# A change to a kernel

A Trainium2 kernel in raw Bass. Each change is traced through the code before it is run; then its result is given, and at the end why.

## The inputs

From the reference program:

~~~python
D_MODEL = 2048
BATCH = 1
SEQ = 512
DEPTH = 2
GRID_W = 64
CTX_LEN = 256
HEAD_DIM = 128
N_Q_HEADS = 12
N_KV_HEADS = 4
GQA_GROUP = N_Q_HEADS // N_KV_HEADS
WINDOW = 128
BLOCK = WINDOW
ATTN_WIDTH = N_Q_HEADS * HEAD_DIM
KV_WIDTH = N_KV_HEADS * HEAD_DIM
FOURIER_WIDTH = D_MODEL - ATTN_WIDTH
FOURIER_GROUPS = 4
FOURIER_GROUP_DIM = FOURIER_WIDTH // FOURIER_GROUPS
MIX0_WIDTH = ATTN_WIDTH + FOURIER_WIDTH
SPLIT0 = (ATTN_WIDTH, ATTN_WIDTH + KV_WIDTH, ATTN_WIDTH + 2 * KV_WIDTH,
          ATTN_WIDTH + 2 * KV_WIDTH + FOURIER_WIDTH)
IN0_WIDTH = ATTN_WIDTH + 2 * KV_WIDTH + FOURIER_WIDTH + MIX0_WIDTH
POOL_WINDOWS = (2, 4, 8, 16)
POOL_GROUPS = len(POOL_WINDOWS)
POOL_WIDTH = D_MODEL
POOL_GROUP_DIM = POOL_WIDTH // POOL_GROUPS
IN1_WIDTH = 2 * POOL_WIDTH
ROPE_BASE = 10000.0
ROPE_PAIRS_PER_AXIS = HEAD_DIM // 4
RMS_EPS = 1e-6
kernel_name = "hybrid_swa_fourier_pool_prefix_dit"
_drawn_inputs = setup_inputs
def setup_inputs(seed: int = 0) -> dict:
    key = jax.random.key(seed)
    ks = jax.random.split(key, 20)
    D = D_MODEL
    nrm = jax.random.normal
    f32 = jnp.float32
    return {
        "x": nrm(ks[0], (BATCH, SEQ, D), f32),
        "c": nrm(ks[1], (BATCH, D), f32),
        "ctx": nrm(ks[2], (BATCH, CTX_LEN, D), f32),
        "c_ctx": nrm(ks[3], (D,), f32),
        "l0_norm": 1.0 + 0.1 * nrm(ks[4], (D,), f32),
        "l0_w_mod": nrm(ks[5], (D, 3 * D), f32) * (0.5 * D ** -0.5),
        "l0_b_mod": 0.02 * nrm(ks[6], (3 * D,), f32),
        "l0_w_in": nrm(ks[7], (D, IN0_WIDTH), f32) * D ** -0.5,
        "l0_sink": nrm(ks[8], (N_Q_HEADS,), f32),
        "l0_w_f": nrm(ks[9], (FOURIER_GROUPS, FOURIER_GROUP_DIM, FOURIER_GROUP_DIM), f32) * FOURIER_GROUP_DIM ** -0.5,
        "l0_w_out": nrm(ks[10], (MIX0_WIDTH, D), f32) * MIX0_WIDTH ** -0.5,
        "l1_norm": 1.0 + 0.1 * nrm(ks[11], (D,), f32),
        "l1_w_mod": nrm(ks[12], (D, 3 * D), f32) * (0.5 * D ** -0.5),
        "l1_b_mod": 0.02 * nrm(ks[13], (3 * D,), f32),
        "l1_w_in": nrm(ks[14], (D, IN1_WIDTH), f32) * D ** -0.5,
        "l1_w_grp": nrm(ks[15], (POOL_GROUPS, POOL_GROUP_DIM, POOL_GROUP_DIM), f32) * POOL_GROUP_DIM ** -0.5,
        "l1_scale": 1.0 + 0.1 * nrm(ks[16], (POOL_WIDTH,), f32),
        "l1_w_out": nrm(ks[17], (POOL_WIDTH, D), f32) * POOL_WIDTH ** -0.5,
        "final_norm": 1.0 + 0.1 * nrm(ks[18], (D,), f32),
    }
def setup_inputs(seed=0):
    import zlib
    import numpy as np
    out = dict(_drawn_inputs(seed))
    spreads = {}
    factors = {'ctx': 4.68,
     'l0_norm': 4.558,
     'l0_b_mod': 7.149,
     'l0_sink': 8.0,
     'l1_b_mod': 4.23,
     'l1_scale': 15.145,
     'l1_norm': 3.361}
    for name, (base, spread) in spreads.items():
        noise = np.random.default_rng([zlib.crc32(name.encode()), seed]).standard_normal(out[name].shape)
        drawn = base * np.exp(spread * noise) if base else spread * noise
        out[name] = __import__('jax').numpy.asarray(drawn.astype(out[name].dtype))
    for name, factor in factors.items():
        out[name] = (out[name] * factor).astype(out[name].dtype)
    return out
~~~

## The kernel

This version passes the check below. Parts that the changes do not touch are left out, as marked.

~~~python
from contextlib import ExitStack
import numpy as np
import concourse.bass as bass
from concourse import mybir
P = 128
D = 2048
SEQ = 512
CTX = 256
KT = D // P
GROUP = 4
COLS = GROUP * P
HALVES = KT // 2
HEADS, KV_HEADS = 12, 4
GQA = HEADS // KV_HEADS
BLOCKS = SEQ // P
CTX_TILES = CTX // P
STEPS = BLOCKS * GQA
FG = 4
POOL_WINDOWS = (16, 8, 4, 2)
PAD = 8
WIDE = SEQ + 2 * PAD
SCALE = float(P) ** -0.5
EPS = 1e-6
MASKED = -1.0e30
RAW_SLOTS = 4
# ... lines 26 to 34 stand in the diff
POOL_BANKS = (UPPER, LOWER, UPPER, LOWER)
M_V, M_F, M_Q, M_Z, M_O, M_U, M_O1, M_END = starts(1, 1, 3, 4, 4, 1, 2)
H_X, H_MIX0, H_L1, H_MIX1 = starts(2 * KT, KT, KT)
# ... lines 38 to 42 left out
V_C, V_BM0, V_BMB, V_G0, V_G1, V_GF, V_LS, V_SINK, V_ID, V_END = starts(
    2 * KT, 4 * KT, 4 * KT, KT, KT, KT, KT, HEADS, 2)
# ... lines 45 to 52 left out
        self.eng, self.sem, self.base, self.n = eng, sem, 0, 0
    def link(self, ins):
        self.n += 1
        ins.then_inc(self.sem, 1)
        self.eng.wait_ge(self.sem, self.base + self.n)
    def loop(self, i, per, first=0):
        self.before, self.per = self.n, per
# ... lines 60 to 65 left out
def score_width(k):
    first, end = block_tiles(k // GQA)
    return (end - first) * P + CTX + 1
# ... lines 69 to 84 stand in the diff
            return scope.enter_context(nc.sbuf_tensor(name, shape, dt))
        def sem(name):
            return whole.enter_context(nc.semaphore(name))
        raw = sb("raw", [P, RAW_SLOTS, 2, COLS], F32)
        w_hi = sb("w_hi", [P, 2, 2, COLS], F32R)
        w_lo = sb("w_lo", [P, 2, 2, COLS], F32R)
        h_hi = sb("h_hi", [P, KT, SEQ], F32R)
        h_lo = sb("h_lo", [P, KT, SEQ], F32R)
        main = sb("main", [P, KT, SEQ], F32)
        tmp = sb("tmp", [P, 2, WIDE], F32)
        scratch = sb("scratch", [P, SEQ], F32)
# ... lines 96 to 103 stand in the diff
        modv = sb("modv", [P, 4, KT], F32)
        gain = sb("gain", [P, 3, KT], F32)
        edges = sb("edges", [P, GROUP, 2, PAD], F32)
        stat = sb("stat", [P, 4, 2], F32)
        zbias = sb("zbias", [P, 2, GROUP], F32)
        modchunk = sb("modchunk", [P, 2, D // 2], F32)
        cond_row = sb("cond_row", [P, D], F32)
        rope = sb("rope", [P, 2, SEQ], F32)
# ... lines 112 to 118 left out
                hc_hi = sb("hc_hi", [P, KT, CTX], F32R, z)
                hc_lo = sb("hc_lo", [P, KT, CTX], F32R, z)
# ... lines 121 to 134 left out
                v_hi = sb("v_hi", [P, BLOCKS + CTX_TILES, P], F32R, z)
# ... lines 136 to 143 left out
        def kv_part(at, shape):
            n = int(np.prod(shape))
            view = kvmem[:, at:at + n]
            return view if len(shape) == 1 else view.rearrange("p (a b) -> p a b", a=shape[0])
        k_keys, k_values, k_kc, k_vc, k_rope, _ = starts(*[n * KV_HEADS for n in (SEQ, SEQ, CTX, CTX)], 2 * SEQ)
        keys = kv_part(k_keys, [KV_HEADS, SEQ])
        values = kv_part(k_values, [BLOCKS, KV_HEADS * P])
        keys_c = kv_part(k_kc, [KV_HEADS, CTX])
        values_c = kv_part(k_vc, [CTX_TILES, KV_HEADS * P])
        probs_cols = 5 * P + 1
# ... lines 154 to 159 stand in the diff
        rstd_c = kv_part(k_kc + SEQ, [CTX])
        mod_rows = kvmem[:, k_vc:k_vc + COLS]
        cond_cols = kv_part(k_vc + COLS, [KT, 32])
# ... lines 163 to 172 stand in the diff
            tiles, j = score_width(k) // P, k % GQA
            return (dst[:, 0:tiles, j * P:(j + 1) * P],
                    ps_flat[:, 6 * 512:6 * 512 + tiles * P].rearrange("p (t q) -> p t q", q=P))
# ... lines 176 to 188 stand in the diff
        cond_row_landed, cond_row_tanh = sem("cond_row_landed"), sem("cond_row_tanh")
        cond_row_ready = sem("cond_row_ready")
        squared, sq_summed, sq_added = sem("squared"), sem("sq_summed"), sem("sq_added")
        ssum_done, var_ready, rstd_ready = sem("ssum_done"), sem("var_ready"), sem("rstd_ready")
        hi_ready, lo_ready, weights_used = sem("hi_ready"), sem("lo_ready"), sem("weights_used")
        tile_ready, split_hi, split_done = sem("tile_ready"), sem("split_hi"), sem("split_done")
        bank_done, bank_free = sem("bank_done"), sem("bank_free")
        cbank_done, cbank_free = sem("cbank_done"), sem("cbank_free")
# ... lines 197 to 201 left out
        scores_done, negmax_ready = sem("scores_done"), sem("negmax_ready")
# ... lines 203 to 210 left out
        z_ready = sem("z_ready")
        tok_summed, tok_ready, root_ready = sem("tok_summed"), sem("tok_ready"), sem("root_ready")
# ... lines 213 to 233 stand in the diff
            sp.wait_ge(stored, 16 * (KT - len(LATE_POOL_TILES)))
        @block.gpsimd
# ... lines 236 to 247 stand in the diff
                for j in range(2):
                    pool.wait_ge(acc_step, q * 2 + (j - 1))
                    load(modb[q * 2 + j], j)
            for k, t in enumerate(LATE_POOL_TILES):
# ... lines 252 to 254 left out
                nc.gpsimd.tensor_tensor(main[:, t], main[:, t], rstd[:], ALU.mult).then_inc(pool_out, 1)
                pool.wait_ge(pool_out, k + 1)
                pool.dma_start(outT[t], main[:, t]).then_inc(pool_stored, 16)
            pool.wait_ge(pool_stored, 16 * len(LATE_POOL_TILES))
# ... lines 259 to 275 stand in the diff
            def split(index, x, dst, bias=None):
                act.wait_ge(tile_ready, index + 1 - (KT if index >= H_L1 else 0))
                if bias is None:
                    ins = nc.scalar.copy(dst, x)
                else:
                    ins = nc.scalar.activation(dst, x, ACT.Identity, bias=bias)
                ins.then_inc(split_hi, 1)
            def group(n, b, evac=None, ctx_banks=None, side=None, grp=0):
                for s in range(HALVES - 1):
                    hi(n, s + 2, grp=grp)
                    if side:
                        side(s)
                if evac:
                    for m in range(GROUP):
                        act.wait_ge(bank_done, b * GROUP + m + 1)
                        nc.scalar.copy(evac(m), ps[:, BANKS[b][m]]).then_inc(bank_free, 1)
                else:
                    act.wait_ge(bank_done, (b + 1) * GROUP)
                if ctx_banks:
# ... lines 295 to 339 stand in the diff
                    act.wait_ge(roped, free)
                act.wait_ge(bank_free, b * GROUP + k % GROUP + 1)
# ... lines 342 to 352 left out
            def piece(dst, src):
                nc.scalar.activation(dst, src, ACT.Identity).then_inc(piece_hi, 1)
            def keys_and_first_queries(i):
# ... lines 356 to 362 stand in the diff
            act.dma_start(dft_tok[:], dft_tok_in).then_inc(fft_landed, 16)
            def copy_mixers(s):
# ... lines 365 to 394 left out
            def tanh_bank(b, ready, m):
                act.wait_ge(bank_done, b * GROUP + (m + 1))
                act.wait_ge(tile_ready, ready + (m - 1))
                nc.scalar.activation(tmp[:, m % 2, 0:SEQ], ps[:, m], ACT.Tanh, scale=0.5).then_inc(tanh_done, 1)
            def residual_squares(b, added, t0):
                for m in range(GROUP):
                    act.wait_ge(bank_free, b * GROUP + (m + 1))
                    act.wait_ge(sq_added, added + (m + 1))
# ... lines 403 to 414 stand in the diff
                        if last and 2 * s < EARLY:
                            split(H_MIX0 + 2 * s, main[:, 2 * s], h_hi[:, 2 * s])
                            split(H_MIX0 + 2 * s + 1, main[:, 2 * s + 1], h_hi[:, 2 * s + 1])
# ... lines 418 to 530 left out
            nc.scalar.copy(rstd[:], ps[:, ROOT_BANKS[1]]).then_inc(root_copied, 1)
        @block.vector
        def _(dve):
            chain = Chain(dve, own)
# ... lines 535 to 541 stand in the diff
                dve.wait_ge(chunk_landed[half], (cg * GROUP + (j // 2 + 1)) * 16)
                nc.vector.tensor_tensor_reduce(
                    out=modchunk[:, half], in0=modchunk[:, half], in1=cond_row[:, half * (D // 2):(half + 1) * (D // 2)],
                    scale=0.5, scalar=0.0, op0=ALU.mult, op1=ALU.add,
                    accum_out=modacc[:, half, j // 2:j // 2 + 1]).then_inc(acc_step, 1)
# ... lines 547 to 565 left out
            def variance(k, sums, dst, n):
                if k > 2:
                    dve.wait_ge(ssum_done, k - 2)
                if k > 1:
                    dve.wait_ge(var_ready, k - 1)
                chain.link(nc.vector.tensor_scalar(scratch[:, 0:n], sums, 1.0 / D, EPS, ALU.mult, ALU.add))
                nc.vector.reciprocal(dst, scratch[:, 0:n]).then_inc(var_ready, 1)
            def normed(x, dst, g, r):
                nc.vector.scalar_tensor_tensor(out=dst, in0=x, scalar=g, in1=r, op0=ALU.mult,
                                               op1=ALU.mult).then_inc(tile_ready, 1)
            def split(index, x, hi_part, dst, shift=None):
                dve.wait_ge(split_hi, index + 1)
                h = hi_part.bitcast(F32)
                if shift is None:
                    ins = nc.vector.tensor_tensor(dst, x, h, ALU.subtract)
                else:
                    ins = nc.vector.scalar_tensor_tensor(out=dst, in0=x, scalar=shift, in1=h, op0=ALU.add,
                                                         op1=ALU.subtract)
                ins.then_inc(split_done, 1)
# ... lines 585 to 614 left out
            def gate_mix(b, done, t0, buf):
                for m in range(GROUP):
                    dve.wait_ge(tanh_done, done + (m + 1))
                    t = tmp[:, m % 2, 0:SEQ]
                    nc.vector.scalar_tensor_tensor(out=t, in0=t, scalar=1.0, in1=ps[:, m], op0=ALU.add,
                                                   op1=ALU.mult).then_inc(bank_free, 1)
                    dve.wait_ge(bank_free, b * GROUP + (m + 1))
                    nc.vector.scalar_tensor_tensor(out=buf[:, t0 + m], in0=buf[:, t0 + m], scalar=0.5, in1=t,
# ... lines 623 to 630 stand in the diff
                                                      op0=ALU.add, op1=ALU.mult))
            chain.link(nc.vector.tensor_scalar(cond[:], cond[:], 0.5, None, ALU.mult))
            nc.vector.tensor_copy(cond_cols[:, :, 0:2], cond[:]).then_inc(cond_ready, 1)
# ... lines 634 to 665 stand in the diff
                    nc.vector.tensor_copy(keys_c[:, m], ps[:, 4 + m // 2, (m % 2) * CTX:(m % 2 + 1) * CTX]
                                          ).then_inc(cbank_free, 1)
            def finish_values():
                for m in range(CTX_TILES):
                    dve.wait_ge(cbank_done, GROUP + m + 1)
# ... lines 671 to 677 left out
            def fourier_beside(s):
# ... lines 679 to 682 left out
                if 0 <= g < FG:
                    dve.wait_ge(odd_ready, g + 1)
# ... lines 685 to 693 stand in the diff
            fold(0)
            fold(1)
            group(G_Q, M_Q, side=fourier_beside)
            group(G_Q + 1, M_Q + 1, side=rotate_beside(GROUP, lambda m: main[:, GROUP + m]))
            def piece(count, dst, src, hi_part):
                dve.wait_ge(piece_hi, count)
                nc.vector.tensor_tensor(dst, src, hi_part.bitcast(F32), ALU.subtract).then_inc(piece_ready, 1)
# ... lines 701 to 709 left out
            def attention(i, first=False, last=False):
                for k in range(STEPS + 2):
                    par = k % 2
                    if k in BLOCK_SLOTS:
                        n = BLOCK_SLOTS.index(k)
                        dve.wait_ge(pv_done, i * BLOCKS + (n + 1))
                        nc.vector.tensor_scalar(main[:, bass.ds(i * GQA + FG, GQA), n * P:(n + 1) * P],
                                                ps[:, 7, P:512].rearrange("p (j q) -> p j q", j=GQA),
                                                1.0, None, ALU.mult).then_inc(y_done, 1)
                    if k < STEPS:
                        width = score_width(k)
                        dve.wait_ge(scores_done, i * STEPS + (k + 1))
                        chain.link(nc.vector.tensor_reduce(stat[:, 0, par:par + 1], ps_flat[:, S_END - width:S_END],
# ... lines 723 to 729 stand in the diff
                        s = UNIT_SLOTS.index(k)
                        lo(i + G_Z, s + 2)
# ... lines 732 to 842 left out
            for i in range(1, GROUP):
                group(G_U + i, None, lambda: normed_banks(i), side=pool_beside(i - 1))
            def bias_job(g, j):
                for r in range(2):
# ... lines 847 to 853 stand in the diff
                        ins = nc.vector.scalar_tensor_tensor(out=bias_acc[g % 2], in0=raw[:, j % RAW_SLOTS, r],
                                                             scalar=shift, in1=bias_acc[g % 2],
                                                             op0=ALU.mult, op1=ALU.add)
# ... lines 857 to 928 left out
        def _(pe):
            def mm(out, lhsT, rhs, start, stop):
                return nc.tensor.matmul(out, lhsT, rhs, start=start, stop=stop, skip_group_check=True)
# ... lines 932 to 935 left out
            def unit_bank(s, m, bank):
                for r in range(2):
                    kt, cols = 2 * s + r, slice(m * P, (m + 1) * P)
                    ins = three(ps[:, bank], w_hi[:, s % 2, r, cols], w_lo[:, s % 2, r, cols],
                                h_hi[:, kt], h_lo[:, kt], kt == 0, kt == KT - 1)
                return ins
            def context_bank(s, m):
                for r in range(2):
                    kt, cols = 2 * s + r, slice(m * P, (m + 1) * P)
                    ins = three(ps[:, 4 + m // 2, (m % 2) * CTX:(m % 2 + 1) * CTX], w_hi[:, s % 2, r, cols],
                                w_lo[:, s % 2, r, cols], hc_hi[:, kt], hc_lo[:, kt], kt == 0 and m % 2 == 0, kt == KT - 1)
                return ins
# ... lines 948 to 961 left out
            def group(n, b, split_base=None, beside=None):
                for s in range(HALVES):
                    if split_base is not None:
                        pe.wait_ge(split_done, split_base + 2 * s + 2)
                    if s == 0:
                        pe.wait_ge(bank_free, (b - 1) * GROUP)
                    for m in range(GROUP):
# ... lines 969 to 1017 stand in the diff
                    if s == 0 and m >= 2:
                        pe.wait_ge(cbank_free, 2 * m - 2)
                    ins = token_bank(s, m, BANKS[B_V][m])
# ... lines 1021 to 1076 left out
            def scores(i, k):
# ... lines 1078 to 1084 left out
                at, window, past = 512 - (end - first) * P, slice(first * P, end * P), slice(SEQ, SEQ + CTX)
                three(ps[:, 4, at:512], qh, ql, k_hi[:, window], k_lo[:, window], True, False)
                if n > first:
                    mm(ps[:, 4, at:at + P], identb, masks[:, 0], False, False)
                if end > n + 1:
# ... lines 1090 to 1097 stand in the diff
                    pe.wait_ge(y_done, i * BLOCKS + k // GQA)
# ... lines 1099 to 1215 left out
def stream(w, col_groups):
    parts = [w[:, g * COLS:(g + 1) * COLS].reshape(-1, 2, P, COLS).transpose(0, 2, 1, 3).reshape(-1, P, 2 * COLS)
             for g in col_groups]
    return np.concatenate(parts)
# ... lines 1220 to 1224 left out
    pairs = P // 4
# ... lines 1226 to 1244 left out
    edges = np.ones((GROUP, 2, PAD))
    for g, w in enumerate(POOL_WINDOWS):
        for e, first in enumerate((0, SEQ - PAD)):
# ... lines 1248 to 1256 left out
def layouts(x, c, ctx, c_ctx, l0_norm, l0_w_mod, l0_b_mod, l0_w_in, l0_sink, l0_w_f, l0_w_out,
# ... lines 1258 to 1261 left out
    out0 = stream(l0_w_out.reshape(KT, P, D)[mixed].reshape(D, D), range(4))
    down = range(GROUP - 1, -1, -1)
    in1 = stream(l1_w_in, down)
    grp = np.concatenate([stream(l1_w_grp[g], [0]) for g in down])
    gate1 = stream(l1_w_in, [GROUP + g for g in down])
# ... lines 1267 to 1274 stand in the diff
        per_partition(l0_norm), per_partition(l1_norm), per_partition(final_norm), per_partition(l1_scale.reshape(GROUP, D // GROUP)[list(down)].reshape(D)), sink,
# ... lines 1276 to 1285 stand in the diff
    import concourse.bacc as bacc
# ... lines 1287 to 1290 left out
    for name, a in {**layouts(**{k: np.asarray(v) for k, v in inputs.items()}), **constants()}.items():
        arrays[f"in_{name}"] = np.ascontiguousarray(a)
        args.append(nc.dram_tensor(f"in_{name}", a.shape, mybir.dt.from_np(a.dtype), kind="ExternalInput").ap())
# ... lines 1294 to 1297 left out
~~~

## The check

Each version is built for the chip and then run in the instruction-level simulator with its race detector on. The run must end, and the outputs must be finite and agree with the reference within bounds. A version can fail by a data race, a semaphore race, a deadlock, NaN or inf, wrong values, a read of memory that it has not written, or a refusal by the build. The simulator fills memory that was never written with NaN and refuses most reads of bytes that still belong to an earlier tile.

## Change 1, to the kernel above

~~~diff
--- before.py
+++ after.py
@@ -26,9 +26,11 @@
 def starts(*sizes):
     return np.cumsum((0,) + sizes).tolist()
 G_K, G_V, G_F, G_Q, G_Z, G_O, G_U, G_GRP, G_Z1, G_O1, G_END = starts(1, 1, 1, 3, 4, 4, 4, 1, 4, 4)
-MODS = 8
-MOD_UNITS = MODS * HALVES
-MOD_ROUNDS = MOD_UNITS // RAW_SLOTS
+PAIRS = KT // 2
+BATCHES = PAIRS * GROUP
+BATCH_SLOTS = 3
+RAW_LANDINGS = len(range(0, BATCHES, BATCH_SLOTS))
+assert RAW_LANDINGS == len(range(1, BATCHES, BATCH_SLOTS))
 B_K, B_V, B_F, B_Q, B_Z, B_O, B_U, B_Z1, B_O1 = starts(1, 1, 1, 3, 4, 4, 4, 4)
 LOWER, UPPER = (0, 1, 2, 3), (4, 5, 6, 7)
 BANKS = ([LOWER, (6, 7, 4, 5), (2, 3, 0, 1), UPPER, LOWER, UPPER] + [LOWER] * 4 + [UPPER, LOWER] * 8)
@@ -69,16 +71,24 @@
 UNIT_SLOTS = (2, 4, 6, 8, 10, 12, 13)
 QUERY_SLOTS = (1, 4, 7)
 JOB_SLOTS = (1, 3, 5, 7, 9, 11, 12, 13)
-BANK_STEPS = (2,) * STEPS + (4, 4)
+BANK_STEPS = (4,) + (2,) * (STEPS - 1) + (3, 3)
 BLOCK_SLOTS = (4, 7, 10, 13)
 LATE_POOL_TILES = (0, 1, 2, 3)
 MIXER_SLOT, FFT_SLOT = 5, 1
+def opening_steps():
+    def lagging(first, lag):
+        return [min(max(0, -(-3 * (t + 1 - first) // 2)), max(0, t + 1 - lag)) for t in range(BATCHES)]
+    x, c = [0] + lagging(10, 6) + [28, 32], [0] + lagging(13, 8) + [28, 32]
+    return [(range(x[t], x[t + 1]), range(c[t], c[t + 1])) for t in range(BATCHES + 2)]
+OPENING = opening_steps()
+TURN_STEPS = [max(4 * p + 5, 7) for p in range(PAIRS)]
+SUM_X_STEP, SUM_C_STEP = 7, 12
 BIAS_BANKS = (0, 4)
 HALF = SEQ // 2
 EVEN_TILES, ODD_TILES = 3, 2
 EVEN_COLS, ODD_COLS = HALF + 1, HALF - 1
 TURN_COLS = EVEN_TILES * EVEN_COLS + ODD_TILES * ODD_COLS
-def build(nc, weights, modb, cond_in, xT, ctxT, vectors, wf, ident_in, identb_in, masks_in, rope_in, dft_tok_in,
+def build(nc, mod0, weights, modb, cond_in, xT, ctxT, vectors, wf, ident_in, identb_in, masks_in, rope_in, dft_tok_in,
           dft_ch_in, edges_in, outT):
     with ExitStack() as whole:
         def sb(name, shape, dt, scope=whole):
@@ -96,8 +106,8 @@
         vec = sb("vec", [P, V_END], F32)
         ones_r = sb("ones_r", [P, P], F32R)
         ones = ones_r[:].bitcast(F32)
-        sink_hi = sb("sink_hi", [P, HEADS, 2], F32R)
-        sink_lo = sb("sink_lo", [P, HEADS, 2], F32R)
+        sink_rows = sb("sink_rows", [P, HEADS, 2], F32R)
+        sink_high = sb("sink_high", [P, HEADS], F32R)
         cond = sb("cond", [P, KT, 2], F32)
         cond_t = sb("cond_t", [P, KT, 2], F32)
         mod0_v = sb("mod0_v", [P, 2, KT, 2], F32)
@@ -154,6 +164,7 @@
         probs = [kv_part(k_rope, [probs_cols]), tmp[:].rearrange("p a n -> p (a n)")[:, 0:probs_cols]]
         ident = kv_part(k_rope + 5 * P + 2, [P])
         identb = kv_part(k_rope + 6 * P + 2, [P // 2]).bitcast(BF16)
+        key_raw = kv_part(k_rope, [2, COLS])
         masks = kv_part(k_rope + 6 * P + 2 + P // 2, [P]).bitcast(BF16).rearrange("p (a n) -> p a n", a=2)
         ctx_t = kv_part(k_keys, [KT, CTX])
         rstd_x = kv_part(k_kc, [SEQ])
@@ -163,10 +174,12 @@
         ssum = ubuf[:, 0, 0:SEQ]
         ps = whole.enter_context(nc.psum_tensor("ps", [P, 8, 512], F32))
         ps_flat = ps[:].rearrange("p b n -> p (b n)")
-        MOD_BANK, TOK_BANK, ROOT_BANKS = 4, 4, (5, 6)
+        ROW_BANKS, TOK_BANK, ROOT_BANKS = (6, 7), 4, (5, 6)
         bias_acc = [ubuf[:, 1, 0:SEQ], ubuf[:, 2, 0:SEQ]]
         zbuf = [ubuf[:, 0, 0:SEQ], ubuf[:, 3, 0:SEQ]]
-        row_tanh = modchunk[:].rearrange("p a n -> p (a n)")
+        row_tanh = tmp[:].rearrange("p a n -> p (a n)")[:, 0:D // 2]
+        mod_units = [raw[:, j] for j in range(RAW_SLOTS)] + [
+            modchunk[:, j].rearrange("p (a n) -> p a n", a=2) for j in range(2)]
         last_squares = [tmp[:, 0, 0:SEQ], tmp[:, 1, 0:SEQ], scratch[:], ubuf[:, 1, 0:SEQ]]
         root_rows, eye = ubuf[:, 2, 0:SEQ], ubuf[:, 3, 0:P]
         def turned_tiles(k, dst):
@@ -176,13 +189,15 @@
         S_END = 6 * 512 - 256 + 1
         raw_landed = [sem(f"raw_landed{i}") for i in range(RAW_SLOTS)]
         chunk_landed = [sem(f"chunk_landed{i}") for i in range(2)]
-        x_landed = sem("x_landed")
+        batch_landed = [sem(f"batch_landed{i}") for i in range(2)]
+        key_landed = sem("key_landed")
+        x_landed = [sem(f"x_landed{i}") for i in range(4)]
         res_landed = sem("res_landed")
         ctx_landed, vec_landed, rope_landed = sem("ctx_landed"), sem("vec_landed"), sem("rope_landed")
         fft_landed, attn_landed, stored = sem("fft_landed"), sem("attn_landed"), sem("stored")
         ones_ready, own = sem("ones_ready"), sem("own")
         cond_tanh, cond_ready = sem("cond_tanh"), sem("cond_ready")
-        mod_used = sem("mod_used")
+        mod_used, mod0_ready, tokens_summed = sem("mod_used"), sem("mod0_ready"), sem("tokens_summed")
         sinks_ready, sinks_hi_ready = sem("sinks_ready"), sem("sinks_hi_ready")
         rows_ready, rows_turned = sem("rows_ready"), sem("rows_turned")
         acc_step, modv_ready = sem("acc_step"), sem("modv_ready")
@@ -213,21 +228,29 @@
         root_spread, root_copied, eye_landed = sem("root_spread"), sem("root_copied"), sem("eye_landed")
         gained, out_ready, pool_out = sem("gained"), sem("out_ready"), sem("pool_out")
         pool_stored = sem("pool_stored")
+        def squares_added(index):
+            return index if index < KT else index - 1
         block = whole.enter_context(nc.Block())
         @block.sync
         def _(sp):
             def load(src, slot):
                 sp.dma_start(raw[:, slot].rearrange("p a n -> p (a n)"), src).then_inc(raw_landed[slot], 16)
+            def load_batch(k):
+                for r in range(2):
+                    slot = 2 * (k % BATCH_SLOTS) + r
+                    landed = raw_landed[slot] if slot < RAW_SLOTS else batch_landed[slot - RAW_SLOTS]
+                    sp.dma_start(mod_units[slot].rearrange("p a n -> p (a n)"), mod0[2 * k + r]).then_inc(landed, 16)
+            for k in range(BATCHES):
+                if k >= BATCH_SLOTS:
+                    sp.wait_ge(mod_used, k + 1 - BATCH_SLOTS)
+                load_batch(k)
             for j in range(RAW_SLOTS):
-                load(weights[j], j)
-            with sp.Fori(1, MOD_ROUNDS + 1) as q:
+                sp.wait_ge(mod_used, BATCHES - 1 + j // 2)
+                load(weights[HALVES + j], j)
+            with sp.Fori(1, (G_END - 1) * HALVES // RAW_SLOTS) as q:
                 for j in range(RAW_SLOTS):
-                    sp.wait_ge(mod_used, q * RAW_SLOTS + (j + 1 - RAW_SLOTS))
-                    load(weights[q * RAW_SLOTS + j], j)
-            with sp.Fori(1, G_END * HALVES // RAW_SLOTS) as q:
-                for j in range(RAW_SLOTS):
-                    sp.wait_ge(lo_ready, q * RAW_SLOTS + (j + 1 - RAW_SLOTS))
-                    load(weights[q * RAW_SLOTS + (j + MOD_UNITS)], j)
+                    sp.wait_ge(lo_ready, q * RAW_SLOTS + (HALVES + j + 1 - RAW_SLOTS))
+                    load(weights[q * RAW_SLOTS + (HALVES + j)], j)
             for t in range(len(LATE_POOL_TILES), KT):
                 sp.wait_ge(out_ready, t + 1 - len(LATE_POOL_TILES))
                 sp.dma_start(outT[t], main[:, t]).then_inc(stored, 16)
@@ -236,12 +259,24 @@
         def _(pool):
             def load(src, slot):
                 pool.dma_start(modchunk[:, slot], src).then_inc(chunk_landed[slot], 16)
+            for q in range(4):
+                pool.dma_start(main[:, 4 * q:4 * q + 4].rearrange("p t n -> p (t n)"), xT[q]).then_inc(x_landed[q], 16)
+            pool.dma_start(ctx_t.rearrange("p t n -> p (t n)"), ctxT).then_inc(ctx_landed, 16)
+            def load_keys(u):
+                if u:
+                    pool.wait_ge(lo_ready, u)
+                pool.dma_start(key_raw.rearrange("p a n -> p (a n)"), weights[u]).then_inc(key_landed, 16)
+            load_keys(0)
             pool.dma_start(cond_row[:], cond_in).then_inc(cond_row_landed, 16)
+            for u in range(1, HALVES):
+                load_keys(u)
+            pool.dma_start(rope[:], rope_in).then_inc(rope_landed, 16)
+            pool.dma_start(edges[:], edges_in).then_inc(rope_landed, 16)
+            pool.wait_ge(lo_ready, HALVES)
             pool.dma_start(ident, ident_in).then_inc(attn_landed, 16)
             pool.dma_start(identb, identb_in).then_inc(attn_landed, 16)
             pool.dma_start(masks, masks_in).then_inc(attn_landed, 16)
-            pool.wait_ge(cond_row_ready, 1)
-            pool.wait_ge(mod_used, MOD_UNITS)
+            pool.wait_ge(mod_used, BATCHES)
             for j in range(2):
                 load(modb[j], j)
             with pool.Fori(1, M_END * HALVES // 2) as q:
@@ -259,17 +294,25 @@
         @block.scalar
         def _(act):
             def hi(n, j, grp=0, free=True):
-                slot = j % RAW_SLOTS
-                act.wait_ge(raw_landed[slot], (n * 2 + (j // RAW_SLOTS + 1 + MOD_ROUNDS)) * 16)
+                if isinstance(n, int) and n == G_K and j < HALVES:
+                    act.wait_ge(key_landed, (j + 1) * 16)
+                    src = key_raw
+                else:
+                    act.wait_ge(raw_landed[j % RAW_SLOTS], (n * 2 + (j // RAW_SLOTS - 1 + RAW_LANDINGS)) * 16)
+                    src = raw[:, j % RAW_SLOTS]
                 if grp is None:
                     act.wait_ge(p_used, 2 * (j - 2) + 2)
                 elif free and j <= HALVES:
                     act.wait_ge(weights_used, (n - grp) * (HALVES - 1) + (j - 1))
-                nc.scalar.copy(w_hi[:, j % 2], raw[:, slot]).then_inc(hi_ready, 1)
-            def square(index, x, n):
-                if index >= 2:
-                    act.wait_ge(sq_summed, index - 1)
-                nc.scalar.activation(tmp[:, index % 2, 0:n], x, ACT.Square).then_inc(squared, 1)
+                nc.scalar.copy(w_hi[:, j % 2], src).then_inc(hi_ready, 1)
+            def square(index):
+                x, dst, n = ((main[:, index], rstd_x, SEQ) if index < KT else
+                             (ctx_t[:, index - KT], rstd_c, CTX))
+                if index % KT:
+                    dst = tmp[:, index % 2, 0:n]
+                if index >= 2 and squares_added(index - 2):
+                    act.wait_ge(sq_summed, squares_added(index - 2))
+                nc.scalar.activation(dst, x, ACT.Square).then_inc(squared, 1)
             def root(k, dst):
                 act.wait_ge(var_ready, k)
                 nc.scalar.activation(dst, dst, ACT.Sqrt).then_inc(rstd_ready, 1)
@@ -295,45 +338,48 @@
                     act.wait_ge(cbank_done, ctx_banks)
                 hi(n, HALVES + 1)
             act.dma_start(vec[:], vectors).then_inc(vec_landed, 16)
-            for q in range(4):
-                part = slice(4 * q, 4 * q + 4)
-                act.dma_start(main[:, part], xT[part].rearrange("t p n -> p t n")).then_inc(x_landed, 16)
-            act.dma_start(ctx_t, ctxT.rearrange("t p n -> p t n")).then_inc(ctx_landed, 16)
-            act.dma_start(rope[:], rope_in).then_inc(rope_landed, 16)
-            act.dma_start(edges[:], edges_in).then_inc(rope_landed, 16)
             act.wait_ge(vec_landed, 16)
             nc.scalar.activation(cond_t[:].rearrange("p t v -> p (t v)"), vec[:, V_C:V_BM0], ACT.Tanh,
                                  scale=0.5).then_inc(cond_tanh, 1)
-            act.wait_ge(cond_row_landed, 16)
-            nc.scalar.activation(row_tanh, cond_row[:], ACT.Tanh, scale=0.5).then_inc(cond_row_tanh, 1)
             act.wait_ge(sinks_ready, 1)
-            nc.scalar.copy(sink_hi[:, :, 0], vec[:, V_SINK:V_ID]).then_inc(sinks_hi_ready, 1)
-            def mod_square(cg, s):
-                if cg not in range(1, 5):
-                    return
-                index = HALVES * (cg - 1) + s
-                if index == 0:
-                    act.wait_ge(x_landed, 64)
-                if index == KT:
+            nc.scalar.copy(sink_high[:], vec[:, V_SINK:V_ID])
+            nc.scalar.copy(sink_rows[0:32, :, 0], vec[0:32, V_SINK:V_ID]).then_inc(sinks_hi_ready, 1)
+            def copy_rows(p):
+                act.wait_ge(mod_used, GROUP * (p + 1))
+                if p:
+                    act.wait_ge(rows_turned, p)
+                nc.scalar.copy(mod_rows, ps[:, ROW_BANKS[p % 2]]).then_inc(rows_ready, 1)
+            def split_pair(p, v):
+                for r in range(2):
+                    t = 2 * p + r
+                    x, dst = ((main[:, t], h_hi[:, t]), (ctx_t[:, t], hc_hi[:, t]))[v]
+                    split(H_X + 4 * p + 2 * v + r, x, dst, mod0_v[:, 0, t, v:v + 1])
+            for index in range(KT):
+                if index % 4 == 0:
+                    act.wait_ge(x_landed[index // 4], 16)
+                square(index)
+            copy_rows(0)
+            root(1, rstd_x)
+            for p in range(PAIRS):
+                hi(G_K, p, free=p >= 2)
+                if p == 0:
+                    copy_rows(1)
+                split_pair(p, 0)
+                if p == 0:
                     act.wait_ge(ctx_landed, 16)
-                if index < KT:
-                    square(index, main[:, index], SEQ)
-                else:
-                    square(index, ctx_t[:, index - KT], CTX)
-            for cg in range(MODS):
-                for s in range(HALVES):
-                    mod_square(cg, s)
-                act.wait_ge(mod_used, (cg + 1) * HALVES)
-                if cg:
-                    act.wait_ge(rows_turned, cg)
-                nc.scalar.copy(mod_rows, ps[:, cg % 2]).then_inc(rows_ready, 1)
-            root(1, rstd_x)
-            root(2, rstd_c)
-            hi(G_K, 0, free=False)
-            hi(G_K, 1, free=False)
-            for t in range(KT):
-                split(H_X + 2 * t, main[:, t], h_hi[:, t], mod0_v[:, 0, t, 0:1])
-                split(H_X + 2 * t + 1, ctx_t[:, t], hc_hi[:, t], mod0_v[:, 0, t, 1:2])
+                    for index in range(KT, 2 * KT):
+                        square(index)
+                    root(2, rstd_c)
+                split_pair(p, 1)
+                if 0 < p < PAIRS - 1:
+                    copy_rows(p + 1)
+                if p in (2, 3):
+                    half = slice((p - 2) * (D // 2), (p - 1) * (D // 2))
+                    if p == 2:
+                        act.wait_ge(cond_row_landed, 16)
+                    else:
+                        act.wait_ge(cond_row_ready, 1)
+                    nc.scalar.activation(row_tanh, cond_row[:, half], ACT.Tanh, scale=0.5).then_inc(cond_row_tanh, 1)
             def swap(k, src, dst, free):
                 b = (B_K, B_Q, B_Q + 1, B_Q + 2)[k // GROUP]
                 if free is not None:
@@ -356,7 +402,12 @@
                 piece(k_hi[:, 0:SEQ], keys[:, i])
                 piece(k_hi[:, SEQ:], keys_c[:, i])
                 piece(q_hi[:, 0], main[:, bass.ds(i * GQA + FG, GQA), 0:P])
-            group(G_K, B_K, lambda m: keys[:, m], ctx_banks=GROUP)
+            hi(G_K, HALVES)
+            for m in range(GROUP):
+                act.wait_ge(bank_done, m + 1)
+                nc.scalar.copy(keys[:, m], ps[:, BANKS[B_K][m]]).then_inc(bank_free, 1)
+            act.wait_ge(cbank_done, GROUP)
+            hi(G_K, HALVES + 1)
             group(G_V, B_V, lambda m: values[:, m], ctx_banks=GROUP + CTX_TILES, side=swap_beside(0, lambda m: keys[:, m]))
             act.dma_start(dft_ch[:], dft_ch_in).then_inc(fft_landed, 16)
             act.dma_start(wf_sb[:], wf.rearrange("g p n -> p g n")).then_inc(fft_landed, 16)
@@ -403,12 +454,12 @@
                     nc.scalar.activation(tmp[:, m % 2, 0:SEQ], main[:, t0 + m], ACT.Square).then_inc(squared, 1)
             def reload_x(q):
                 act.wait_ge(split_done, H_MIX0 + 4 * q + 4)
-                part = slice(4 * q, 4 * q + 4)
-                act.dma_start(main[:, part], xT[part].rearrange("t p n -> p t n")).then_inc(res_landed, 16)
+                act.dma_start(main[:, 4 * q:4 * q + 4].rearrange("p t n -> p (t n)"), xT[q]).then_inc(res_landed, 16)
             def attention(i, first=False, last=False):
-                piece(v_hi[:, 0:BLOCKS], values[:, :, bass.ds(i * P, P)])
-                piece(v_hi[:, BLOCKS:], values_c[:, :, bass.ds(i * P, P)])
                 for k in range(STEPS + 2):
+                    if k == 1:
+                        piece(v_hi[:, 0:BLOCKS], values[:, :, bass.ds(i * P, P)])
+                        piece(v_hi[:, BLOCKS:], values_c[:, :, bass.ds(i * P, P)])
                     if k in UNIT_SLOTS:
                         s = UNIT_SLOTS.index(k)
                         hi(i + G_Z, s + 2)
@@ -535,7 +586,8 @@
             modv_flat = modv[:].rearrange("p a t -> p (a t)")
             def lo(n, j):
                 dve.wait_ge(hi_ready, n * HALVES + (j + 1))
-                nc.vector.tensor_tensor(w_lo[:, j % 2], raw[:, j % RAW_SLOTS], w_hi[:, j % 2].bitcast(F32),
+                src = key_raw if isinstance(n, int) and n == G_K and j < HALVES else raw[:, j % RAW_SLOTS]
+                nc.vector.tensor_tensor(w_lo[:, j % 2], src, w_hi[:, j % 2].bitcast(F32),
                                         ALU.subtract).then_inc(lo_ready, 1)
             def job(cg, j):
                 half = j % 2
@@ -623,8 +675,7 @@
                                                    op0=ALU.mult, op1=ALU.mult).then_inc(tile_ready, 1)
             nc.vector.memset(ones, 1.0).then_inc(ones_ready, 1)
             nc.vector.memset(cond_cols, 0.0)
-            nc.vector.memset(sink_hi[:].bitcast(F32), 0.0)
-            nc.vector.memset(sink_lo[:].bitcast(F32), 0.0)
+            nc.vector.memset(sink_rows[:].bitcast(F32), 0.0)
             dve.wait_ge(cond_tanh, 1)
             c_in = vec[:, V_C:V_BM0].rearrange("p (t v) -> p t v", v=2)
             chain.link(nc.vector.scalar_tensor_tensor(out=cond[:], in0=cond_t[:], scalar=1.0, in1=c_in,
@@ -634,32 +685,58 @@
             sinks = vec[:, V_SINK:V_ID]
             nc.vector.tensor_scalar(sinks, sinks, 1.0 / SCALE, None, ALU.mult).then_inc(sinks_ready, 1)
             dve.wait_ge(sinks_hi_ready, 1)
-            chain.link(nc.vector.tensor_tensor(sink_lo[:, :, 0], sinks, sink_hi[:, :, 0].bitcast(F32), ALU.subtract))
-            dve.wait_ge(cond_row_tanh, 1)
-            nc.vector.scalar_tensor_tensor(out=cond_row[:], in0=row_tanh, scalar=1.0, in1=cond_row[:],
-                                           op0=ALU.add, op1=ALU.mult).then_inc(cond_row_ready, 1)
-            dve.wait_ge(sq_summed, 2 * KT)
-            variance(1, ps[:, 5], rstd_x, SEQ)
-            variance(2, ps[:, 6, 0:CTX], rstd_c, CTX)
-            lo(G_K, 0)
-            lo(G_K, 1)
-            dve.wait_ge(rows_turned, MODS)
-            mod0_flat = mod0_v[:].rearrange("p a t v -> p (a t v)")
-            chain.link(nc.vector.tensor_tensor(mod0_flat, ps[:, MOD_BANK, 0:4 * KT], vec[:, V_BM0:V_BMB], ALU.add))
-            for v in range(2):
-                ins = nc.vector.scalar_tensor_tensor(out=gain[:, v], in0=mod0_v[:, 1, :, v], scalar=1.0,
-                                                     in1=vec[:, V_G0:V_G1], op0=ALU.add, op1=ALU.mult)
-            chain.link(ins)
-            dve.wait_ge(rstd_ready, 2)
-            def normed_pair(t):
-                normed(main[:, t], main[:, t], gain[:, 0, t:t + 1], rstd_x)
-                normed(ctx_t[:, t], ctx_t[:, t], gain[:, 1, t:t + 1], rstd_c)
-            normed_pair(0)
-            for t in range(KT):
-                if t + 1 < KT:
-                    normed_pair(t + 1)
-                split(H_X + 2 * t, main[:, t], h_hi[:, t], h_lo[:, t], mod0_v[:, 0, t, 0:1])
-                split(H_X + 2 * t + 1, ctx_t[:, t], hc_hi[:, t], hc_lo[:, t], mod0_v[:, 0, t, 1:2])
+            low = slice(32, 64)
+            chain.link(nc.vector.tensor_tensor(sink_rows[low, :, 0], sinks[low], sink_high[low].bitcast(F32), ALU.subtract))
+            def add_up(index):
+                if index % KT:
+                    dst, n = (rstd_x, SEQ) if index < KT else (rstd_c, CTX)
+                    dve.wait_ge(squared, index + 1)
+                    if index % KT > 1:
+                        dve.wait_ge(sq_summed, squares_added(index - 1))
+                    nc.vector.tensor_tensor(dst, dst, tmp[:, index % 2, 0:n], ALU.add).then_inc(sq_summed, 1)
+            for index in range(KT):
+                add_up(index)
+            dve.wait_ge(tokens_summed, 1)
+            variance(1, ps[:, 0], rstd_x, SEQ)
+            biases = vec[:, V_BM0:V_BMB].rearrange("p (a t v) -> p a t v", a=2, v=2)
+            def modulation(p):
+                pair = slice(2 * p, 2 * p + 2)
+                dve.wait_ge(rows_turned, p + 1)
+                nc.vector.tensor_tensor(mod0_v[:, :, pair], ps[:, ROW_BANKS[p % 2], 0:2 * GROUP].rearrange(
+                    "p (a t v) -> p a t v", a=2, v=2), biases[:, :, pair], ALU.add).then_inc(mod0_ready, 1)
+                dve.wait_ge(mod0_ready, p + 1)
+                for v in range(2):
+                    ins = nc.vector.scalar_tensor_tensor(out=gain[:, v, pair], in0=mod0_v[:, 1, pair, v], scalar=1.0,
+                                                         in1=vec[:, V_G0 + 2 * p:V_G0 + 2 * p + 2], op0=ALU.add,
+                                                         op1=ALU.mult)
+                chain.link(ins)
+            def split_pair(p, v):
+                x, rstd_v, hi_part, lo_part = ((main, rstd_x, h_hi, h_lo), (ctx_t, rstd_c, hc_hi, hc_lo))[v]
+                for t in (2 * p, 2 * p + 1):
+                    normed(x[:, t], x[:, t], gain[:, v, t:t + 1], rstd_v)
+                if v == 0:
+                    lo(G_K, p)
+                for r in range(2):
+                    t = 2 * p + r
+                    split(H_X + 4 * p + 2 * v + r, x[:, t], hi_part[:, t], lo_part[:, t], mod0_v[:, 0, t, v:v + 1])
+            for p in range(PAIRS):
+                modulation(p)
+                if p == 0:
+                    dve.wait_ge(rstd_ready, 1)
+                split_pair(p, 0)
+                if p == 0:
+                    for index in range(KT, 2 * KT):
+                        add_up(index)
+                    dve.wait_ge(tokens_summed, 2)
+                    variance(2, ps[:, 5, 0:CTX], rstd_c, CTX)
+                    dve.wait_ge(rstd_ready, 2)
+                split_pair(p, 1)
+                if p in (2, 3):
+                    half = slice((p - 2) * (D // 2), (p - 1) * (D // 2))
+                    dve.wait_ge(cond_row_tanh, p - 1)
+                    nc.vector.scalar_tensor_tensor(out=cond_row[:, half], in0=row_tanh, scalar=1.0,
+                                                   in1=cond_row[:, half], op0=ALU.add,
+                                                   op1=ALU.mult).then_inc(cond_row_ready, 1)
             def finish_keys():
                 for m in range(GROUP):
                     dve.wait_ge(cbank_done, 2 * (m // 2) + 2)
@@ -685,9 +762,11 @@
                     even, odd = ps[:, 2 + g % 2, 1:HALF], tmp[:, g % 2, 0:ODD_COLS]
                     nc.vector.tensor_tensor(main[:, g, 1:HALF], even, odd, ALU.subtract)
                     nc.vector.tensor_tensor(main[:, g, SEQ - 1:HALF:-1], even, odd, ALU.add).then_inc(fft_free, 1)
-            group(G_K, None, finish_keys)
+            lo(G_K, HALVES)
+            finish_keys()
+            lo(G_K, HALVES + 1)
             dve.wait_ge(rope_landed, 32)
-            dve.wait_ge(cond_row_ready, 1)
+            dve.wait_ge(cond_row_ready, 2)
             group(G_V, M_V, finish_values, side=rotate_beside(0, lambda m: keys[:, m]))
             group(G_F, M_F)
             nc.vector.memset(folded[:, :, 1, 0:1], 0.0)
@@ -723,7 +802,7 @@
                                                            AX.X, ALU.max))
                         nc.vector.tensor_scalar(stat[:, 1, par:par + 1], stat[:, 0, par:par + 1], -SCALE, None,
                                                 ALU.mult).then_inc(negmax_ready, 1)
-                    if k == 0:
+                    if k == 1:
                         piece(i * PIECES + 4, v_lo[:, 0:BLOCKS], values[:, :, bass.ds(i * P, P)], v_hi[:, 0:BLOCKS])
                         piece(i * PIECES + 5, v_lo[:, BLOCKS:], values_c[:, :, bass.ds(i * P, P)], v_hi[:, BLOCKS:])
                     if k in UNIT_SLOTS:
@@ -847,7 +926,7 @@
                     kt = 2 * j + r
                     if r == 0:
                         dve.wait_ge(raw_landed[j % RAW_SLOTS],
-                                    ((G_Z1 + g) * 2 + j // RAW_SLOTS + 1 + MOD_ROUNDS) * 16)
+                                    ((G_Z1 + g) * 2 + j // RAW_SLOTS - 1 + RAW_LANDINGS) * 16)
                     shift = modv[:, 1, kt:kt + 1]
                     if kt:
                         dve.wait_ge(bias_step, g * KT + kt)
@@ -969,49 +1048,65 @@
                         unit(n, s, m, BANKS[b][m])
                     if beside:
                         beside(s)
-            def mod_square(cg, s):
-                if cg not in range(1, 5):
-                    return
-                index = HALVES * (cg - 1) + s
-                t, bank, n = (index, 5, SEQ) if index < KT else (index - KT, 6, CTX)
-                pe.wait_ge(squared, index + 1)
-                mm(ps[:, bank, 0:n], ones, tmp[:, index % 2, 0:n], t == 0, t == KT - 1).then_inc(sq_summed, 1)
-            def turn_rows(cg):
-                pe.wait_ge(rows_ready, cg + 1)
+            def sum_tokens(index, bank, squares, n):
+                pe.wait_ge(sq_summed, squares_added(index))
+                mm(ps[:, bank, 0:n], ones, squares, True, True).then_inc(tokens_summed, 1)
+            def turn_rows(p):
+                pe.wait_ge(rows_ready, p + 1)
                 for m in range(GROUP):
-                    at = (cg * GROUP + m) * 2
-                    ins = mm(ps[:, MOD_BANK, at:at + 2], mod_rows[:, m * P:(m + 1) * P],
+                    ins = mm(ps[:, ROW_BANKS[p % 2], 2 * m:2 * m + 2], mod_rows[:, m * P:(m + 1) * P],
                              vec[:, V_ID:V_END], m == 0, True)
                 ins.then_inc(rows_turned, 1)
+            def modulate(k):
+                p, b = divmod(k, GROUP)
+                if b == 0 and p >= 2:
+                    pe.wait_ge(mod0_ready, p - 1)
+                for i in range(GROUP):
+                    slot = 2 * (k % BATCH_SLOTS) + i // 2
+                    if i % 2 == 0:
+                        landed = raw_landed[slot] if slot < RAW_SLOTS else batch_landed[slot - RAW_SLOTS]
+                        pe.wait_ge(landed, (k // BATCH_SLOTS + 1) * 16)
+                    ins = mm(ps[32 * i:32 * i + 32, ROW_BANKS[p % 2]], cond_cols[:, GROUP * b + i],
+                             mod_units[slot][:, i % 2], b == 0, b == GROUP - 1)
+                ins.then_inc(mod_used, 1)
+            def key_chunk(index):
+                u, m = divmod(index, GROUP)
+                if m == 0:
+                    pe.wait_ge(lo_ready, u + 1)
+                    pe.wait_ge(split_done, 4 * u + 2)
+                if index == 0:
+                    pe.wait_ge(var_ready, 1)
+                ins = unit_bank(u, m, BANKS[B_K][m])
+                if u == HALVES - 1:
+                    ins.then_inc(bank_done, 1)
+            def context_chunk(index):
+                u, m = divmod(index, GROUP)
+                if m == 0:
+                    pe.wait_ge(split_done, 4 * u + 4)
+                if index == 0:
+                    pe.wait_ge(var_ready, 2)
+                ins = context_bank(u, m)
+                if u == HALVES - 1:
+                    ins.then_inc(cbank_done, 1)
+                elif m == GROUP - 1:
+                    ins.then_inc(weights_used, 1)
             pe.wait_ge(ones_ready, 1)
             pe.wait_ge(cond_ready, 1)
-            for cg in range(MODS):
-                for s in range(HALVES):
-                    unit_index = cg * HALVES + s
-                    pe.wait_ge(raw_landed[unit_index % RAW_SLOTS], (unit_index // RAW_SLOTS + 1) * 16)
-                    for r in range(2):
-                        kt = 2 * s + r
-                        part = slice(32 * (kt % 4), 32 * (kt % 4) + 32)
-                        ins = mm(ps[part, cg % 2], cond_cols[:, kt], raw[:, unit_index % RAW_SLOTS, r],
-                                 kt < 4, kt >= KT - 4)
-                    ins.then_inc(mod_used, 1)
-                    mod_square(cg, s)
-                    if s == 1 and cg:
-                        turn_rows(cg - 1)
-            turn_rows(MODS - 1)
-            for s in range(HALVES):
-                pe.wait_ge(split_done, 4 * s + 4)
-                for m in range(GROUP):
-                    if m == 0:
-                        pe.wait_ge(lo_ready, s + 1)
-                    ins = unit_bank(s, m, BANKS[B_K][m])
-                    if s == HALVES - 1:
-                        ins.then_inc(bank_done, 1)
-                    ins = context_bank(s, m)
-                    if s == HALVES - 1:
-                        ins.then_inc(cbank_done, 1)
-                    elif m == GROUP - 1:
-                        ins.then_inc(weights_used, 1)
+            for k, (key_part, context_part) in enumerate(OPENING):
+                if k < BATCHES:
+                    modulate(k)
+                if k == SUM_X_STEP:
+                    sum_tokens(KT - 1, 0, rstd_x, SEQ)
+                if k == SUM_C_STEP:
+                    sum_tokens(2 * KT - 1, 5, rstd_c, CTX)
+                if k in TURN_STEPS and k < BATCHES:
+                    turn_rows(TURN_STEPS.index(k))
+                for index in key_part:
+                    key_chunk(index)
+                if k == BATCHES:
+                    turn_rows(PAIRS - 1)
+                for index in context_part:
+                    context_chunk(index)
             for s in range(HALVES):
                 pe.wait_ge(lo_ready, G_V * HALVES + s + 1)
                 for m in range(GROUP):
@@ -1090,8 +1185,7 @@
                     mm(ps[:, 4, 512 - P:512], identb, masks[:, 1], False, True)
                 three(ps[:, 5, 0:CTX], qh, ql, k_hi[:, past], k_lo[:, past], True, True)
                 head = i * GQA + j
-                mm(ps[:, 5, CTX:CTX + 2], ones_r[:], sink_hi[:, head], False, False)
-                mm(ps[:, 5, CTX:CTX + 2], ones_r[:], sink_lo[:, head], False, True).then_inc(scores_done, 1)
+                mm(ps[:, 5, CTX:CTX + 2], ones_r[:], sink_rows[:, head], False, True).then_inc(scores_done, 1)
             def turn(i, k):
                 pe.wait_ge(probs_ready, i * STEPS + (k + 1))
                 if k and k % GQA == 0:
@@ -1267,8 +1361,9 @@
     out1 = stream(l1_w_out.reshape(GROUP, D // GROUP, D)[list(down)].reshape(D, D), range(4))
     cond = np.stack([per_partition(c[0]), per_partition(c_ctx)], axis=2).reshape(P, -1)
     b0 = per_partition(l0_b_mod)
+    pairs = [np.concatenate([np.arange(2 * p * P, 2 * (p + 1) * P) + a * D for a in range(2)]) for p in range(PAIRS)]
     sink = np.zeros((P, HEADS), np.float32)
-    sink[0] = l0_sink
+    sink[[0, 32]] = l0_sink
     unit_rows = np.tile(np.eye(32, 2, dtype=np.float32), (4, 1))
     vectors = np.concatenate([
         cond, np.repeat(b0[:, 0:2 * KT], 2, axis=1), b0[:, 2 * KT:], per_partition(l1_b_mod),
@@ -1276,10 +1371,12 @@
         unit_rows,
     ], axis=1)
     return {
-        "weights": np.concatenate([stream(l0_w_mod, range(8)), in0, out0, in1, grp, gate1, out1]),
+        "mod0": np.concatenate([stream(l0_w_mod[:, pair], [0]) for pair in pairs]),
+        "weights": np.concatenate([in0, out0, in1, grp, gate1, out1]),
         "modb": np.concatenate([rows(l0_w_mod[:, 2 * D:]), rows(l1_w_mod)]),
         "cond": np.broadcast_to(c[0], (P, D)),
-        "xT": x[0].T.reshape(KT, P, SEQ), "ctxT": ctx[0].T.reshape(KT, P, CTX),
+        "xT": x[0].T.reshape(4, 4, P, SEQ).transpose(0, 2, 1, 3).reshape(4, P, 4 * SEQ),
+        "ctxT": ctx[0].T.reshape(KT, P, CTX).transpose(1, 0, 2).reshape(P, KT * CTX),
         "vectors": vectors, "wf": l0_w_f,
     }
 def kernel(**inputs):
~~~

### Trace

1. Hunks in order.
 - Constants: `BATCHES` = 8 × 4 = 32, `BATCH_SLOTS` = 3, `RAW_LANDINGS` = 11. The schedule is `OPENING`, `TURN_STEPS`, `SUM_X_STEP` = 7, `SUM_C_STEP` = 12.
 - Buffers: `sink_rows`/`sink_high` replace `sink_hi`/`sink_lo`. New views are `key_raw`, `row_tanh` in `tmp`, and six `mod_units` (four raw slots, two modchunk halves). `ROW_BANKS` = (6, 7).
 - Semaphores: `batch_landed`, `key_landed`, four `x_landed`, `mod0_ready`, `tokens_summed`.
 - Sync: `mod0` batches first, then weights from unit 8. Pool: x, ctx, key units, rope, masks.
 - Scalar: `hi`, `square`, `copy_rows` and `split_pair` are interleaved by pair. The `v_hi` pieces move to step 1 of attention.
 - Vector: `add_up`, `modulation(p)`, `split_pair(p, v)`, half rows of `cond_row`.
 - PE: one loop over `OPENING` mixes `modulate`, `sum_tokens`, `turn_rows` and the key and context chunks. Sinks take one matmul.
 - Host layouts: `mod0`, `xT`, `ctxT`, and sink rows 0 and 32.

2. Raw slot counts. Slots 0 and 1 take batches 0, 3, …, 30, which is 11 landings. Slots 2 and 3 take 1, 4, …, 31, also 11. Slots 4 and 5 take 10. Weight unit 8 (n=1, j=0) is landing 12 of slot 0, and `hi` waits for 2 + 0 - 1 + 11 = 12, so the two agree. `G_K` with j=8 gives 0 + 2 - 1 + 11 = 12, the same unit. Reload of slots 0 and 1 waits `BATCHES - 1 + j // 2` = 31, when batch 30 is used; slots 2 and 3 wait 32. `G_END` = 27, so 26 × 8 / 4 = 52 rounds, the first of them outside the loop, and the last round ends at unit 215. This counting holds.

3. Are the overlaid bytes sound? `key_raw` takes 2 × 512 = 1024 floats from `k_rope`, exactly the 2 × SEQ reserved. `ident`, `identb` and `masks` lie over it, and their loads follow `pool.wait_ge(lo_ready, HALVES)`, after the last reader of key unit 7. Each key reload waits `lo_ready` u, and `lo` itself follows `hi_ready`, so both readers are done. `mod_rows` (512) and `cond_cols` (16 × 32) fill the 1024 floats at `k_vc`.

4. Sinks. Scalar fills rows 0 to 31 with the rounded value; Vector fills rows 32 to 63 with the remainder. Both inputs of that subtract and its output start at partition 32, so quadrants match. Rows 64 up stay zero from the memset, which precedes `sinks_ready`. Host rows 0 and 32 alone hold the sink, so `ones_r` sums high plus low once. `sink_high` is written by a copy without an increment, ahead of the copy that raises `sinks_hi_ready`; the Trainium skill's PSUM page calls the ScalarE queue strict FIFO, which supports the start order, and the detector's view of completion between those two copies is not printed.

5. The schedule's first trips on PE. Steps 0 to 3 run `modulate(0..3)` in bank 6; steps 4 to 7 run pair 1 in bank 7. Step 7 then runs `sum_tokens(15, 0, ...)`, which needs `sq_summed` 15. That comes from `add_up(1..15)` on Vector and the squares on Scalar, which wait only for x. Next is `turn_rows(0)`, needing `rows_ready` 1: `copy_rows(0)` waits for `mod_used` 4, already met. Vector passes `tokens_summed` 1, runs `variance(1, ...)`, and Scalar takes its root. No cycle so far.

6. Steps 8 to 11. `modulate(8)` has p=2, b=0 and waits `mod0_ready` 1. `modulation(0)` on Vector gives it after `rows_turned` 1. Step 9 does `turn_rows(1)`; `copy_rows(1)` needs `mod_used` 8 and `rows_turned` 1, both there. Steps 10 and 11 add key chunks 0 and 1, then 2, since x reaches min(2, 5) = 2 and then 3. Chunk 0 needs `lo_ready` 1 and `split_done` 2, which Vector's `split_pair(0, 0)` supplies; Scalar's half follows `copy_rows(1)`. These close.

7. Step 12, the context sum. The loop body begins with `modulate(k)` and only afterwards tests `k == SUM_C_STEP`. For k=12, `divmod(12, 4)` is (3, 0), so `pe.wait_ge(mod0_ready, p - 1)` asks for 2. Who gives the second increment? Only `modulation(p)` raises `mod0_ready`, once per pair, so value 2 needs `modulation(1)`.

8. Where does Vector stand then? Its loop runs `modulation(0)`, `split_pair(0, 0)`, then, still at p == 0, the context `add_up` calls, then `dve.wait_ge(tokens_summed, 2)`. `modulation(1)` comes only on the next trip, behind that wait.
   `tokens_summed` is raised only in `sum_tokens`: to 1 at step 7 and to 2 at step 12. The second call, `sum_tokens(2 * KT - 1, 5, rstd_c, CTX)`, sits behind `modulate(12)` in PE's program.
   So PE waits for Vector's `modulation(1)` and Vector waits for PE's context sum.

9. Can reordering break that ring? The waits are explicit instructions in each engine's stream. The same page has matmuls starting and completing in program order, and the TensorE page limits reordering to pulling weight loads ahead; neither lets the later sum pass the wait. Another producer of either value was sought: neither Scalar nor the DMA code shown increments `mod0_ready` or `tokens_summed`. The cycle is independent of timing. A context sum at step 11 would precede the wait, but the constant printed is 12.

10. Remaining places. `context_chunk` first appears at step 13 and waits `var_ready` 2, protecting bank 5 against `variance(2, ...)`. `w_hi` slot reuse by `hi(G_K, 2)` waits `weights_used` 1, raised after context unit 0. Units 26 to 31 of the key list finish in steps 32 and 33. `row_tanh` overwrites `tmp` only from p=2 on, after Vector consumed the context squares, since `root(2, ...)` intervenes. The moved `v_hi` pieces shift on both Scalar and Vector to k == 1; the PE waits in the left-out lines cannot be judged.

11. Weighing. The race question about `sink_high` is only possible, and same-engine order speaks for it. The ring in steps 7 and 8 is certain on every schedule and falls in the opening, before any output is stored. The version is expected to stop with PE at `mod0_ready` 2 and Vector at `tokens_summed` 2: a deadlock.

Verdict before the run: it deadlocks (chance of passing: 3 in 100).

### Result

The version deadlocked.

~~~text
DeadlockException: Deadlock detected!
simulate(): machine quiescent with 13 timeline(s) still parked — deadlock:
  Core 0: DVE waits for PE, PE waits for DVE.
  The program has branches, so an instruction said to be still to come may never run.
  Core 0: DVE is stuck at I-2078 (EventSemaphore, just before kernel.py:623): tokens_summed (Sem126) is 1 and must be >= 2. PE I-4729 (Matmult, kernel.py:1010) would add 1, but comes 5 instructions after I-4722, where PE is stuck.
  Core 0: PE is stuck at I-4722 (EventSemaphore, just before kernel.py:1010): mod0_ready (Sem125) is 1 and must be >= 2. DVE I-2090 (TensorTensor, kernel.py:705) would add 1, but comes 7 instructions after I-2078,
~~~

## Trying a fix

Steps 7 and 8 found it: DVE at I-2078 needs `tokens_summed` 2, PE at I-4722 `mod0_ready` 2; the DVE line is cut. `SUM_C_STEP` must precede 12. The schedule repeats the slip: step 15 puts key chunk 8, needing `weights_used` 1, before context chunk 3, which raises it.

~~~diff
--- before.py
+++ after.py
@@ -79,9 +79,9 @@
     def lagging(first, lag):
         return [min(max(0, -(-3 * (t + 1 - first) // 2)), max(0, t + 1 - lag)) for t in range(BATCHES)]
-    x, c = [0] + lagging(10, 6) + [28, 32], [0] + lagging(13, 8) + [28, 32]
+    x, c = [0] + lagging(10, 6) + [28, 32], [0] + lagging(12, 8) + [28, 32]
     return [(range(x[t], x[t + 1]), range(c[t], c[t + 1])) for t in range(BATCHES + 2)]
 OPENING = opening_steps()
 TURN_STEPS = [max(4 * p + 5, 7) for p in range(PAIRS)]
-SUM_X_STEP, SUM_C_STEP = 7, 12
+SUM_X_STEP, SUM_C_STEP = 7, 11
 BIAS_BANKS = (0, 4)
 HALF = SEQ // 2
~~~

At step 11 the context sum needs only `sq_summed` 30, so Vector reaches `modulation(1)` before `modulate(12)`. With `lagging(12, 8)` context chunks 0 and 1 run at step 12, chunk 2 at 13, chunks 3 and 4 at 14, ahead of key chunk 8. Later key units find their context units done, and both lists still end at 32. Left are races the stop hid, and the attention waits left out; a pass is likelier than not. Chance of passing: 83 in 100.

The patched version passed the check.

The pass confirms the two constants together; neither was run alone, so moving the context chunks rests on reading the schedule, and the patched version was not run on a chip. The patch cures the fault: it adds no wait, and only issues the context sum and the early context chunks sooner in PE's order. The interleaving of the modulation with the key and context chunks stays. One remark before the patch needs correcting: the message that is cut off is the last one, which tells where PE is stuck. The one that tells where DVE is stuck is whole.

## Why change 1 failed

The rule is that of two engines with crossed waits: an increment queued behind a wait cannot help to meet it. It comes from the code's own order. Before the change PE summed every square inside its modulation loop and waited there for no modulation from DVE, so no such ring could form.

The second fault has the same rule and a longer path. Key chunk 8 opens unit 2 and waits `lo_ready` 3. DVE's `lo(G_K, 2)` needs Scalar's `hi(G_K, 2)`, which waits `weights_used` 1, and only context chunk 3 raises that. The step body issues `key_part` before `context_part`, so with `lagging(13, 8)` PE would stop at step 15. No run showed this stop. With 12 in place of 13 the increment comes at step 14.

A chip would hang too, at the first ring. The Trainium skill's PSUM page has matmuls start and complete in program order, and its page on debugging hangs lists unsatisfiable waits as a cause.

The trace in hindsight. The forecast of a deadlock was right, by the real cause: steps 7 and 8 decided it and hold.

Step 5 is false in "squares on Scalar, which wait only for x": `square` also waits `sq_summed` at `squares_added(index - 2)`, first at index 3 for the value 1. No cycle follows, since `add_up(1)` needs only squares 0 and 1.

Step 9's remark that a sum at step 11 would precede the wait is borne out by the patched version. Step 10 missed the second ring: it notes that `hi(G_K, 2)` waits for context unit 0, but does not compare the step of key chunk 8 with that of context chunk 3.

The doubt in step 4 about `sink_high` stands in lines the patch leaves unchanged; the patched version passed, which settles it for the detector, not for the chip. Step 10 left the PE waits for the moved `v_hi` pieces to left-out lines. Its "Units 26 to 31 of the key list" are chunk indices, since the key units run from 0 to 7; the count itself holds.

To carry over. When a change interleaves work into one engine's step schedule, list, for each step, every wait in the order issued, and check that none needs an increment that comes later in that engine's own order, whether directly or through the other engines' waits.
